# A change to a kernel

A Trainium2 kernel in raw Bass. Each change is traced through the code before it is run; then its result is given, and at the end why.

## The inputs

From the reference program:

~~~python
D_MODEL = 1024
BATCH = 1
SEQ = 1024
DEPTH = 2
DEC_BATCH = 8
DEC_SEQ = 1
PAST_LEN = 2048
PAGE_SIZE = 128
N_MIXERS = 2
N_MLA_LAYERS = (DEPTH + N_MIXERS - 1) // N_MIXERS
N_SWA_LAYERS = DEPTH // N_MIXERS
NORM_EPS = 1e-6
NEG_INF = -1e30
MLA_HEADS = 16
Q_LORA = 512
KV_LORA = 256
QK_NOPE = 128
QK_ROPE = 64
V_HEAD = 128
ROPE_THETA = 10000.0
MLA_QBLOCK = 128
MLA_WIDTH = MLA_HEADS * V_HEAD
MLA_IN = Q_LORA + KV_LORA + QK_ROPE + MLA_WIDTH
MLA_SCALE = 1.0 / math.sqrt(QK_NOPE + QK_ROPE)
SWA_HEADS = 16
SWA_KV_HEADS = 4
SWA_GROUP = SWA_HEADS // SWA_KV_HEADS
SWA_HEAD_DIM = 64
WINDOW = 128
SWA_Q = SWA_HEADS * SWA_HEAD_DIM
SWA_KV = SWA_KV_HEADS * SWA_HEAD_DIM
SWA_IN = 2 * SWA_Q + 2 * SWA_KV
SWA_SCALE = 1.0 / math.sqrt(SWA_HEAD_DIM)
kernel_name = 'hybrid_mla_swa_sink_decoder_step'
_drawn_inputs = setup_inputs
def setup_inputs(seed: int = 0) -> dict:
    key = jax.random.key(seed)
    ks = jax.random.split(key, 24)
    n_pages = PAST_LEN // PAGE_SIZE
    n_used = DEC_BATCH * n_pages
    n_phys = (5 * n_used + 3) // 4
    swa_buf = min(WINDOW, PAST_LEN)
    def nrm(k, shape, scale=1.0):
        return jax.random.normal(k, shape, jnp.float32) * scale
    def gain(k, shape):
        return 1.0 + 0.05 * jax.random.normal(k, shape, jnp.float32)
    perm = jax.random.permutation(ks[0], n_phys)
    page_table = perm[:n_used].reshape(DEC_BATCH, n_pages).astype(jnp.int32)
    return {
        'x_prompt': nrm(ks[1], (BATCH, SEQ, D_MODEL)),
        'x_sample': nrm(ks[2], (DEC_BATCH, DEC_SEQ, D_MODEL)),
        'cache_ckv': nrm(ks[3], (N_MLA_LAYERS, n_phys, PAGE_SIZE, KV_LORA)),
        'cache_kpe': nrm(ks[4], (N_MLA_LAYERS, n_phys, PAGE_SIZE, QK_ROPE)),
        'state_swa_k': nrm(ks[5], (N_SWA_LAYERS, DEC_BATCH, swa_buf, SWA_KV_HEADS, SWA_HEAD_DIM)),
        'state_swa_v': nrm(ks[6], (N_SWA_LAYERS, DEC_BATCH, swa_buf, SWA_KV_HEADS, SWA_HEAD_DIM)),
        'page_table': page_table,
        'pre_norm': gain(ks[7], (DEPTH, D_MODEL)),
        'post_norm': gain(ks[8], (DEPTH, D_MODEL)),
        'mla_w_in': nrm(ks[9], (N_MLA_LAYERS, D_MODEL, MLA_IN), D_MODEL ** -0.5),
        'mla_q_norm': gain(ks[10], (N_MLA_LAYERS, Q_LORA)),
        'mla_w_qb': nrm(ks[11], (N_MLA_LAYERS, Q_LORA, MLA_HEADS, QK_NOPE + QK_ROPE), Q_LORA ** -0.5),
        'mla_kv_norm': gain(ks[12], (N_MLA_LAYERS, KV_LORA)),
        'mla_w_uk': nrm(ks[13], (N_MLA_LAYERS, KV_LORA, MLA_HEADS, QK_NOPE), KV_LORA ** -0.5),
        'mla_w_uv': nrm(ks[14], (N_MLA_LAYERS, KV_LORA, MLA_HEADS, V_HEAD), KV_LORA ** -0.5),
        'mla_w_o': nrm(ks[15], (N_MLA_LAYERS, MLA_WIDTH, D_MODEL), MLA_WIDTH ** -0.5),
        'swa_w_in': nrm(ks[16], (N_SWA_LAYERS, D_MODEL, SWA_IN), D_MODEL ** -0.5),
        'swa_sinks': nrm(ks[17], (N_SWA_LAYERS, SWA_HEADS)),
        'swa_w_o': nrm(ks[18], (N_SWA_LAYERS, SWA_Q, D_MODEL), SWA_Q ** -0.5),
    }
def setup_inputs(seed=0):
    import zlib
    import numpy as np
    out = dict(_drawn_inputs(seed))
    spreads = {}
    factors = {}
    for name, (base, spread) in spreads.items():
        noise = np.random.default_rng([zlib.crc32(name.encode()), seed]).standard_normal(out[name].shape)
        drawn = base * np.exp(spread * noise) if base else spread * noise
        out[name] = __import__('jax').numpy.asarray(drawn.astype(out[name].dtype))
    for name, factor in factors.items():
        out[name] = (out[name] * factor).astype(out[name].dtype)
    return out
~~~

## The kernel

This version passes the check below. Parts that the changes do not touch are left out, as marked.

~~~python
from contextlib import ExitStack
import concourse.bass as bass
from concourse import mybir
P = 128
D = 1024
SEQ, DEC = 1024, 8
TOK = SEQ + DEC
NT = SEQ // P
KT = D // P
CH = TOK // 3
H = 16
QL, KVL, ROPE, NOPE = 512, 256, 64, 128
PAST, PAGE = 2048, 128
NPG = PAST // PAGE
EPS = 1e-6
# ... lines 16 to 39 left out
    def __init__(self, nc, st, tag, sem=None):
        self.tag = tag
        sem = sem or (lambda name: st.enter_context(nc.semaphore(name)))
        self.landed = [sem(f"w_landed{u}_{tag}") for u in range(2)]
        self.rounded, self.split, self.used = sem(f"w_rounded_{tag}"), sem(f"w_split_{tag}"), sem(f"w_used_{tag}")
# ... lines 45 to 49 left out
        self.raw, self.hi, self.lo = tile(0, "raw", F32), tile(1, "hi", R32), tile(2, "lo", R32)
# ... lines 51 to 56 left out
def load_weights(nc, sp, w, tiles, base, n, begun=False):
# ... lines 58 to 76 left out
def split_weights(nc, pool, w, n, first=0):
# ... lines 78 to 80 left out
def job_matmuls(nc, w, slot, ps, bank, xh, xl, k0, start, stop, tiles=range(KT)):
    for k in tiles:
        first, last = start and k == 0, stop and k == KT - 1
        wh, wl = w.hi[:, slot, k * P:(k + 1) * P], w.lo[:, slot, k * P:(k + 1) * P]
        for x, (wt, xt) in enumerate(((wh, xh), (wh, xl), (wl, xh))):
# ... lines 86 to 109 left out
    first = len(jobs)
# ... lines 111 to 134 left out
    before = (kind, x - (2 if kind in ("k", "qn") else 1))
    own = [JOB_NO[j] for j in JOBS if j[:2] == before]
# ... lines 137 to 147 left out
        self.rounded, self.split = st.enter_context(nc.semaphore("b_w_rounded")), st.enter_context(nc.semaphore("b_w_split"))
    def place(self, nc, offset):
        self.at = offset + 4096
        self.raw = nc.alloc_sbuf_tensor_at("b_w_raw", [P, 2, 512], F32, offset=offset)
        self.hi, self.lo = (nc.alloc_sbuf_tensor_at(f"b_w_{n}", [P, UNIT_COLS], R32, offset=offset + 4096 + i * UNIT_COLS * 4)
                            for i, n in enumerate(("hi", "lo")))
# ... lines 154 to 161 left out
    at, cols = unit_slot(unit)
# ... lines 163 to 169 left out
    ps = g.ps
    def sb(name, shape, dt=F32):
        return memory.enter_context(nc.sbuf_tensor(name, shape, dt))
    def sem(name):
        return st.enter_context(nc.semaphore(name))
    z = sb("a_z", [P, N_Z, TOK])
    w = Weights(nc, st, "a").place(nc, memory)
    xh, xl = sb("a_xh", [P, KT, TOK], R32), sb("a_xl", [P, KT, TOK], R32)
# ... lines 178 to 181 left out
    root = sb("a_root", [P, 2, TOK])
    spread = sb("a_spread", [P, TOK])
    stat = sb("a_stat", [P, 2, NT + 1])
    diag = stage[:].rearrange("p v n -> p (v n)")[:, 0:(NT + 1) * P].rearrange("p (t n) -> p t n", n=P)
# ... lines 186 to 189 left out
    x_summed, rooted, inverted, spaced = sem("a_x_summed"), sem("a_rooted"), sem("a_inverted"), sem("a_spaced")
    replicated, s_made = sem("a_replicated"), sem("a_s_made")
# ... lines 192 to 210 left out
        for dst, src in ((g.ident, a["ident"]), (g.cos, a["cos"]), (g.sin, a["sin"])):
# ... lines 212 to 398 left out
        def job(n, slot):
            pe.wait_ge(w.split, n + 1)
            pe.wait_ge(job_read, n - 1)
            job_matmuls(nc, w, slot, ps, 3 * slot, xh, xl, 0, True, True).then_inc(w.used, 1)
# ... lines 403 to 433 left out
def mla_heads(nc, a, g, st, first):
    ps = g.ps
    def sb(name, shape, dt=F32):
        return st.enter_context(nc.sbuf_tensor(name, shape, dt))
    def sem(name):
        return st.enter_context(nc.semaphore(name))
# ... lines 440 to 460 left out
    scored, maxed, exped, inverted, normed = (sem("b_scored"), sem("b_maxed"), sem("b_exped"),
                                              sem("b_inverted"), sem("b_normed"))
# ... lines 463 to 484 left out
        own = mask[:, SEQ - (t + 1) * P:SEQ]
        return own.rearrange("p (b n) -> p b n", b=2) if t == 4 else own
    def prob_of(n, t):
        own = prob[:, n % 4, 0:(t + 1) * P]
# ... lines 489 to 788 left out
        def job(kind, x, c):
            if (kind, x, c) not in JOB_NO:
                return
            n = JOB_NO[(kind, x, c)]
            bank, at = job_bank(n), unit_slot((kind, x))[0]
            pe.wait_ge(w_split, UNIT_NO[(kind, x)] + 1)
            if n >= N_FIRST:
                bank_read(n - 1)
            elif n >= 4:
                bank_read(n - 4)
            if kind in ("qn", "qr"):
                for k in range(4):
                    own = slice(at + k * P, at + (k + 1) * P)
                    for i, (wt, xt) in enumerate(((w_hi, g.cqh), (w_hi, g.cql), (w_lo, g.cqh))):
                        mm = nc.tensor.matmul(ps[:, bank, 0:CH], wt[:, own], xt[:, k, c * CH:(c + 1) * CH],
                                              start=k == 0 and i == 0, stop=k == 3 and i == 2)
            elif kind == "k":
                for k in range(2):
                    own = slice(at + k * P, at + (k + 1) * P)
                    for i, (wt, xt) in enumerate(((w_hi, g.ckvh), (w_hi, g.ckvl), (w_lo, g.ckvh))):
                        mm = nc.tensor.matmul(ps[:, bank, :], wt[:, own], xt[:, k, c * 512:(c + 1) * 512],
                                              start=k == 0 and i == 0, stop=k == 1 and i == 2)
            else:
                for t in range(2):
                    for k in range(2):
                        own, cols = slice(at + k * 2 * P, at + (k + 1) * 2 * P), slice((2 * c + t) * P, (2 * c + t + 1) * P)
                        for i, (xt, wt) in enumerate(((g.ckvh, w_hi), (g.ckvh, w_lo), (g.ckvl, w_hi))):
                            mm = nc.tensor.matmul(ps[:, bank, t * 2 * P:(t + 1) * 2 * P], xt[:, k, cols], wt[:, own],
                                                  start=k == 0 and i == 0, stop=k == 1 and i == 2)
            mm.then_inc(pj_done, 1)
# ... lines 819 to 930 left out
ROUNDS, QUAD = 2, 4
QPAD = 32
N_TURN = 5
CHUNKS = NPG // 4
# ... lines 935 to 948 left out
def mla_samples(nc, a, g, st, heads, w):
    ps = g.ps
    def at(name, shape, offset, dt=F32):
        return nc.alloc_sbuf_tensor_at(name, shape, dt, offset=g.low + offset)
    def sem(name):
        return st.enter_context(nc.semaphore(name))
    page_bytes = QUAD * NPG * PGW * 4
    first = 8192
# ... lines 957 to 965 left out
    stat = at("c_stat", [P, 12], work + 36896)
# ... lines 967 to 981 left out
    maxed, exped, inverted = sem("c_maxed"), sem("c_exped"), sem("c_inverted")
# ... lines 983 to 1077 left out
        def keep(r, c, s):
            to, src = keep_turned(act, r, c, s)
            nc.scalar.activation(to, src, ACT.Copy).then_inc(act_kept, 1)
# ... lines 1081 to 1129 left out
        for own, to, slots, _, _ in PLACES:
            nc.scalar.activation((g.xo_h if to == "h" else g.xo_l)[:, slots, SEQ:TOK], o_s[:, own, :], ACT.Copy).then_inc(out_hi, 1)
    def vector(dve):
        def keep(r, c, s):
            to, src = keep_turned(dve, r, c, s)
            nc.vector.tensor_copy(to, src).then_inc(dve_kept, 1)
# ... lines 1136 to 1218 left out
        for own, hi_to, hi_slots, lo_to, lo_slots in PLACES:
# ... lines 1220 to 1236 left out
    def turn_rows(pe, r, c, s):
        n = item(r, c, s)
        by_pool = pool_share[r * CHUNKS + c]
        if s == 0:
            pe.wait_ge(page_in[0][r * CHUNKS + c], 16 * 4 * (QUAD - len(by_pool)))
        if s == 2 and by_pool:
            pe.wait_ge(page_in[1][r * CHUNKS + c], 16 * 4 * len(by_pool))
        if n >= 2:
            kept(pe, n - 2)
        for f in range(2):
            for k in range(4):
                mm = nc.tensor.transpose(ps[:, 2 * (n % 2) + f, k * P:(k + 1) * P],
                                         pages[r][:, 4 * c + k, s, f * P:(f + 1) * P], g.ident[:])
        mm.then_inc(rows_turned, 1)
# ... lines 1251 to 1285 left out
        def part(h, wt, x, first=False, last=False):
# ... lines 1287 to 1411 left out
SPLIT = 2 * CH
# ... lines 1413 to 1415 left out
    g.xh = nc.alloc_sbuf_tensor_at("xh", [P, KT, TOK], R32, offset=g.base)
    g.x_raw = nc.alloc_sbuf_tensor_at("x_raw", [P, KT, TOK], F32, offset=g.base)
    def at(name, shape, offset, dt=F32):
        return nc.alloc_sbuf_tensor_at(name, shape, dt, offset=g.base + offset)
    g.xl = at("xl", [P, KT, TOK], 33024, R32)
# ... lines 1421 to 1426 left out
def phase_mla_attention(nc, a, g):
    with ExitStack() as st, ExitStack() as early, ExitStack() as of_first:
        g.table_in, g.qs_kept, g.qs_rope_kept = (st.enter_context(nc.semaphore(n)) for n in ("table_in", "qs_kept", "qs_rope_kept"))
# ... lines 1430 to 1435 left out
        g.mt = nc.alloc_sbuf_tensor_at("mt", [P, KT, TOK], F32, offset=(nc.sbuf_usable_end - KT * TOK * 4) // 64 * 64)
# ... lines 1437 to 1446 left out
        def sem(name):
            return st.enter_context(nc.semaphore(name, num=next(reused)))
# ... lines 1449 to 1497 left out
def out_and_swa_front(nc, a, g, st, w, samples):
    ps = g.ps
# ... lines 1500 to 1502 left out
    def at(name, shape, offset, dt=F32):
        return nc.alloc_sbuf_tensor_at(name, shape, dt, offset=g.base + offset)
    def sem(name):
        num = next(reused, None)
        return st.enter_context(nc.semaphore(name) if num is None else nc.semaphore(name, num=num))
# ... lines 1508 to 1515 left out
    sq_early, sum_early = at("m_sq_early", [P, 2, SPLIT], 156672), at("m_sum_early", [P, SPLIT], 162176)
    raw_more = at("m_raw_more", [P, 2, D], 156672)
    sq_late, sum_late = at("m_sq_late", [P, 3, CH], 164928), at("m_sum_late", [P, CH], 169056)
    h_sum = at("f_sum", [P, TOK], 170432)
    spread = at("f_spread", [P, TOK], 140160)
    stat = at("f_stat", [P, 2, 2 * NT + 2], 113664)
# ... lines 1522 to 1529 left out
    squared_early, summed_early, read_early = sem("m_squared_early"), sem("m_summed_early"), sem("m_read_early")
    squared_late, summed_late, read_late = sem("m_squared_late"), sem("m_summed_late"), sem("m_read_late")
    totals, rooted, inverted, spaced, replicated = (sem("m_totals"), sem("m_rooted"), sem("m_inverted"), sem("m_spaced"),
                                                    sem("m_replicated"))
# ... lines 1534 to 1572 left out
        hi, lo = parts(t)
# ... lines 1574 to 1764 left out
    def tails_stored(eng):
        eng.wait_ge(tail_out, 48)
        eng.wait_ge(g.row_out, 16)
# ... lines 1768 to 1795 left out
    def vector(dve, swa_samples):
        def add_early(j):
            dve.wait_ge(squared_early, j + 1)
            if j >= 2:
                dve.wait_ge(summed_early, j - 1)
            nc.vector.tensor_tensor(sum_early[:], sum_early[:], sq_early[:, j % 2, :], ALU.add).then_inc(summed_early, 1)
        def add_late(j):
            dve.wait_ge(squared_late, j + 1)
            if j >= 2:
                dve.wait_ge(summed_late, j - 1)
            nc.vector.tensor_tensor(sum_late[:], sq_late[:, 0, :] if j == 1 else sum_late[:], sq_late[:, j % 3, :],
                                    ALU.add).then_inc(summed_late, 1)
# ... lines 1808 to 1817 left out
        def to_unit(of, k):
            by = ps[:, 6:8, 0:CH] if of == 0 else ps[:, 7, 0:CH]
            nc.vector.tensor_tensor(halved(of, k), by, halved(of, k), ALU.mult).then_inc(unit, 1)
# ... lines 1821 to 1885 left out
        def scale(n):
# ... lines 1887 to 1892 left out
            own = slice(1 if n == 0 else 0, 3)
# ... lines 1894 to 1929 left out
    def tensor(pe, swa_samples):
        def half_job(t, bank, cs, ks=range(KT)):
            half = t % 2
            for k in ks:
                wh, wl = parts_of(t, k)
                xh, xl = high_of(g, half * KT + k), low_of(g, half * KT + k)
# ... lines 1936 to 1968 left out
        def part(n, k, cs):
            wh, wl = w.hi[:, n, k * P:(k + 1) * P], w.lo[:, n, k * P:(k + 1) * P]
# ... lines 1971 to 2006 left out
        mm.then_inc(w.used, 1)
# ... lines 2008 to 2015 left out
        nc.tensor.matmul(ps[:, 7, :], g.ones[:], diag_last[:, 0:4, :], start=True, stop=True).then_inc(f_replicated, 1)
        nc.tensor.matmul(ps[:, 6, 0:DEC], g.ones[:], diag_last[:, 4, P - DEC:P], start=True, stop=True).then_inc(f_replicated, 1)
# ... lines 2018 to 2022 left out
        mm.then_inc(w.used, 1)
        def job(n, slot):
            split_done(pe, first_f + n)
            job_matmuls(nc, w, slot, ps, 3 * slot, g.xh, g.xl, 0, True, True).then_inc(w.used, 1)
# ... lines 2027 to 2043 left out
    def value_tile(pe, i):
# ... lines 2045 to 2052 left out
        cols = slice(t * P, (t + 1) * P) if t < NT else slice(TOK - P, TOK)
        for k in range(KT):
            kc = slice(k * P, (k + 1) * P)
            for x, (xt, wt) in enumerate(((g.xh, wv_hi), (g.xh, wv_lo), (g.xl, wv_hi))):
                mm = nc.tensor.matmul(ps[:, 6 + i % 2, 0:256], xt[:, k, cols], wt[:, :, kc],
# ... lines 2058 to 2061 left out
    p = Programs(sync, gpsimd, scalar, vector, tensor)
    p.keep_v, p.value_tile, p.all_stored, p.queries_stored, p.gates_stored = keep_v, value_tile, all_stored, queries_stored, gates_stored
    p.gates_scaled, p.gates_done, p.values_done, p.values_made, p.value_made = (gates_scaled, gates_done, values_done, values_made,
# ... lines 2065 to 2070 stand in the diff
        return nc.alloc_sbuf_tensor_at(name, shape, dt, offset=g.base + offset)
    w = Weights(nc, None, "h", sem)
# ... lines 2073 to 2100 stand in the diff
    def split(pool, t):
        hi, lo = parts(t)
        pool.wait_ge(w.landed[t % 2], 16 * (t // 2 + 1))
        nc.gpsimd.tensor_copy(hi, w.raw[:, t % 2, :]).then_inc(w.rounded, 1)
        pool.wait_ge(w.rounded, t + 1)
        nc.gpsimd.tensor_tensor(lo, w.raw[:, t % 2, :], hi.bitcast(F32), ALU.subtract).then_inc(w.split, 1)
    def split_first(pool):
        for t in range(2):
# ... lines 2109 to 2157 stand in the diff
            u = j % 2
            act.wait_ge(w.used, j + 1)
# ... lines 2160 to 2254 stand in the diff
    RING = 3
    def at(name, shape, offset, dt=F32):
        return nc.alloc_sbuf_tensor_at(name, shape, dt, offset=g.base + offset)
    bias = [at(f"s_bias{gp}", [P, 2, R, 256], (191808, 200064)[gp]) for gp in range(2)]
# ... lines 2259 to 2264 left out
    bias_in = [[sem(f"s_bias_in{gp}{ab}") for ab in range(2)] for gp in range(2)]
    q_in = [sem(f"s_q_in{u}") for u in range(RING)]
    gate_in = [sem(f"s_gate_in{u}") for u in range(RING)]
    sunk, scored, biased, exped, inverted, normed = (sem("s_sunk"), sem("s_scored"), sem("s_biased"), sem("s_exped"),
# ... lines 2269 to 2276 left out
        return sum(len(blocks(t)) for gp, t, ab in GROUPS[:n]) + c - blocks(GROUPS[n][1]).start
    def old_blocks(n):
        return sum(GROUPS[k][1] > 0 for k in range(n))
    def sync(sp):
        def load_bias(gp, ab):
            nc.sync.dma_start(bias[gp][:, ab].rearrange("p r k -> p (r k)"),
                              a["swa_bias"][:, (2 * gp + ab) * R * 256:(2 * gp + ab + 1) * R * 256]).then_inc(bias_in[gp][ab], 16)
        def load_q(n):
            gp, t, ab = GROUPS[n]
# ... lines 2286 to 2290 left out
        def load_gate(p):
            gp, t, ab = GROUPS[2 * p]
# ... lines 2293 to 2300 left out
        for ab in range(2):
# ... lines 2302 to 2316 left out
    def gpsimd(pool):
        def sink(n):
            gp, t, ab = GROUPS[n]
# ... lines 2320 to 2322 left out
        def norm(n):
            gp, t, ab = GROUPS[n]
# ... lines 2325 to 2330 left out
        def cut(p):
            gp, t, ab = GROUPS[2 * p]
            rows, cols = slice(gp * R, (gp + 1) * R), slice(t * P, (t + 1) * P)
# ... lines 2334 to 2348 left out
    def scalar(act):
        def exponents(n, heads):
            gp, t, ab = GROUPS[n]
            act.wait_ge(sunk, n + 1)
            for r in heads:
                act.wait_ge(biased, R * n + r + 1)
                cols = slice(keys(t).start, 257)
                nc.scalar.activation(prob[:, n % SC, r, cols], prob[:, n % SC, r, cols], ACT.Exp,
                                     bias=least[:, n % SC, r:r + 1], scale=-1.0,
                                     accum_out=total[:, n % SC, r:r + 1]).then_inc(exped, 1)
# ... lines 2359 to 2365 left out
        def high(p):
            gp, t, ab = GROUPS[2 * p]
            act.wait_ge(gated, p + 1)
            nc.scalar.activation(g.xh[:, gp * R:(gp + 1) * R, t * P:(t + 1) * P], ov[:, p % 2], ACT.Copy).then_inc(y_hi, 1)
# ... lines 2370 to 2392 left out
    def vector(dve):
        def add_bias(n, heads):
            if n >= NG:
# ... lines 2396 to 2402 stand in the diff
                dve.wait_ge(turned, block_no(n - SC, 1) + 1)
            for r in heads:
                hp = (gp * R + r) * 2 + ab
                off = (r % 2) * 256
                nc.vector.tensor_tensor_reduce(prob[:, n % SC, r, keys(t)],
                                               ps[:, 2 * v + r // 2, off + keys(t).start:off + 256],
                                               bias[gp][:, ab, r, keys(t)], 1.0, g.nsinks[:, hp:hp + 1],
                                               ALU.add, ALU.min, least[:, n % SC, r:r + 1]).then_inc(biased, 1)
        def invert(n):
# ... lines 2412 to 2414 left out
            nc.vector.reciprocal(share[:, n % SC, :], total[:, n % SC, :]).then_inc(inverted, 1)
# ... lines 2416 to 2420 left out
        def apply_gate(p):
# ... lines 2422 to 2425 left out
            nc.vector.tensor_tensor(ov[:, p % 2], ps[:, 6 + p % 2, :].rearrange("p (r n) -> p r n", r=R),
                                    gate[:, p % RING], ALU.mult).then_inc(gated, 1)
# ... lines 2428 to 2449 left out
    def tensor(pe):
        def score(n):
            gp, t, ab = GROUPS[n]
# ... lines 2453 to 2460 left out
            for r in range(R):
                off = (r % 2) * 256
# ... lines 2463 to 2466 left out
        def turn(n):
            gp, t, ab = GROUPS[n]
# ... lines 2469 to 2479 left out
        def mix(p):
            gp, t, _ = GROUPS[2 * p]
            if due(p - 1):
                pe.wait_ge(gated, p - 1)
            first = blocks(t).start
            for c in blocks(t):
                pe.wait_ge(pt_act, old_blocks(2 * p + 1) + 1) if c == 0 else pe.wait_ge(pt_dve, 2 * p + 2)
                for ab in range(2):
                    rows, own = slice(ab * 64, ab * 64 + 64), gp * P + ab * 64
# ... lines 2489 to 2508 left out
        for n in range(2, NG - 1):
            if n + 2 < NG:
                score(n + 2)
            if n % 2 == 0:
                mix(n // 2 - 1)
# ... lines 2514 to 2520 stand in the diff
        eng.wait_ge(turned, block_no(NG - 1, 1) + 1)
        eng.wait_ge(mixed, NG // 2)
    def outputs_made(eng, t):
        eng.wait_ge(y_lo, NG // 2 - NT + t + 1)
    def gates_applied(eng):
        eng.wait_ge(gated, NG // 2)
    last.attention_done, last.outputs_made, last.gates_applied, last.samples_made = attention_done, outputs_made, gates_applied, samples.made
    last.tails_stored = front.tails_stored
    front.samples_read = samples.read
    return Programs(sync, gpsimd, scalar, vector, tensor)
def swa_sample_attention(nc, a, g, sem):
    ps = g.ps
    def at(name, shape, offset):
        return nc.alloc_sbuf_tensor_at(name, shape, F32, offset=g.base + offset)
    kst, vs = g.kst, g.vs
    sc_t, sc, pt = at("t_sc_t", [P, P], 113824), at("t_sc", [P, P], 114336), at("t_pt", [P, P], 114848)
    bias = at("t_bias", [P, P], 146336)
    ov = at("t_ov", [P, 8, DEC], 146848)
    sink = at("t_sink", [P, 1], 147104)
    stat = at("t_stat", [P, 6], 147136)
# ... lines 2541 to 2544 left out
    def sync(sp):
        nc.sync.dma_start(bias[:], a["swa_bias_s"]).then_inc(row_in, 16)
# ... lines 2547 to 2552 left out
        for ab in range(2):
            nc.scalar.activation(sc_t[:].rearrange("p (c e) -> p c e", e=2)[:, :, ab],
                                 ps[:, 6 + ab, 0:P].rearrange("p (c e) -> p c e", e=2)[:, :, ab], ACT.Copy).then_inc(s_copied, 1)
    def exponents(act):
        act.wait_ge(chain, 2)
        nc.scalar.activation(sc[:], sc[:], ACT.Exp, bias=stat[:, 0:1], accum_out=stat[:, 1:2])
        nc.scalar.activation(stat[:, 2:3], stat[:, 0:1], ACT.Exp, bias=sink[:]).then_inc(exped, 1)
# ... lines 2560 to 2562 left out
    def high(act):
        act.wait_ge(gated, 2)
        nc.scalar.activation(g.xh[:, :, SEQ:TOK], ov[:], ACT.Copy).then_inc(y_hi, 1)
    def greatest(dve):
        dve.wait_ge(s_turned, 1)
        dve.wait_ge(row_in, 32)
        nc.vector.tensor_tensor(sc[:], ps[:, 6, P:2 * P], bias[:], ALU.add).then_inc(biased, 1)
        dve.wait_ge(biased, 1)
        nc.vector.tensor_reduce(stat[:, 5:6], sc[:], AX.X, ALU.max, negate=True).then_inc(chain, 1)
        dve.wait_ge(chain, 1)
        nc.vector.tensor_scalar(stat[:, 4:5], sink[:], -1.0, None, ALU.mult).then_inc(biased, 1)
        dve.wait_ge(biased, 2)
        nc.vector.tensor_tensor(stat[:, 0:1], stat[:, 5:6], stat[:, 4:5], ALU.min).then_inc(chain, 1)
# ... lines 2576 to 2584 left out
        for ab in range(2):
# ... lines 2586 to 2605 left out
    def read(pe):
# ... lines 2607 to 2624 left out
    p.scores, p.turn_scores, p.turn_prob, p.read, p.mix = scores, turn_scores, turn_prob, read, mix
# ... lines 2626 to 2629 left out
def program(nc, a):
    g = Globals()
    with ExitStack() as ctx:
# ... lines 2633 to 2638 left out
        def sb(st, name, shape, dt=F32):
            return st.enter_context(nc.sbuf_tensor(name, shape, dt))
        def scratch(name, shape, dt=F32):
            return nc.dram_tensor(name, shape, dt, kind="Internal").ap()
        g.ps = ctx.enter_context(nc.psum_tensor("ps", [P, 8, 512], F32))
        g.gate_dram = scratch("gate_scratch", [H, P, SEQ])
        g.o_dram = scratch("o_scratch", [H, P, SEQ])
        g.h1_dram = scratch("h1_scratch", [KT, P, TOK])
# ... lines 2647 to 2649 left out
        g.ident, g.ones = sb(ctx, "ident", [P, P]), sb(ctx, "ones", [P, P])
        g.eps = sb(ctx, "eps", [P, 1])
        g.gains = sb(ctx, "gains", [P, 38])
        with ExitStack() as layer:
# ... lines 2654 to 2658 left out
            with ExitStack() as st:
# ... lines 2660 to 2665 left out
                g.cqh, g.cql = sb(st, "cqh", [P, 4, TOK], R32), sb(st, "cql", [P, 4, TOK], R32)
                g.cq_alias = nc.alloc_sbuf_tensor_at("cq_alias", [P, 8 * TOK], F32, offset=over)
# ... lines 2668 to 2674 stand in the diff
        rows, cols = w.shape
        return w.reshape(rows // D, KT, P, cols // P, P).transpose(3, 0, 2, 1, 4).reshape(-1, P, D)
    def rows(w, k):
        return w.reshape(k, P, -1).transpose(1, 0, 2).reshape(P, -1)
    w_in = x["mla_w_in"][0]
    key, latent = w_in[:, QL + KVL:QL + KVL + ROPE], w_in[:, :QL + KVL]
    swap = np.r_[ROPE // 2:ROPE, 0:ROPE // 2]
    w_in = np.concatenate([latent, key, key[:, swap], w_in[:, QL + KVL + ROPE:]], axis=1)
    heads = np.array([(2 * gp + ab) * 4 + r for gp in range(2) for r in range(4) for ab in range(2)])
    cols = (heads[:, None] * 64 + np.arange(64)[None, :]).reshape(-1)
# ... lines 2685 to 2689 left out
    half = ROPE // 2
# ... lines 2691 to 2699 left out
    bias = np.where((dist >= 0) & (dist < P), slope[:, None, None] * dist, np.float32(1e30)).astype(np.float32)
    bias = bias.reshape(2, 4, 2, P, 2 * P).transpose(3, 0, 2, 1, 4)
# ... lines 2702 to 2705 left out
    return {
# ... lines 2707 to 2710 left out
        "k_w": np.stack([rows(x["mla_w_uk"][0][:, h, :], 2) for h in range(H)]),
        "qn_w": np.stack([rows(w_qb[:, h, :NOPE], 4) for h in range(H)]),
        "qr_w": np.stack([rows(np.concatenate([w_qb[:, e, NOPE + at:NOPE + at + half] for at in (0, half) for e in pair], axis=1), 4) for pair in rope_pairs]),
        "v_w": np.stack([rows(x["mla_w_uv"][0][:, 2 * p:2 * p + 2, :].reshape(KVL, 2 * P), 2) for p in range(H // 2)]),
        "w_uk_turned": x["mla_w_uk"][0].transpose(1, 2, 0),
        "w_uv_heads": np.stack([rows(x["mla_w_uv"][0][:, h, :], 2) for h in range(H)]),
# ... lines 2717 to 2722 stand in the diff
        "cos": np.tile(np.cos(ang), (2, 1)).astype(np.float32), "sin": np.repeat((np.sin(ang) * sign).reshape(2, half, TOK), 2, axis=0).reshape(P, TOK).astype(np.float32),
        "swa_bias": bias.reshape(P, -1),
        "state_kT": old[0].reshape(DEC, P, 2, P).transpose(3, 0, 2, 1), "state_v": old[1].transpose(1, 0, 2),
        "swa_bias_s": np.tile(-slope[:, None] * near[None, :], (DEC, 1)).astype(np.float32),
    }
def kernel(**inputs):
    import numpy as _np
# ... lines 2730 to 2738 left out
    for name, shape in _OUTS:
        a[name] = nc.dram_tensor(f"out_{name}", shape, F32, kind="ExternalOutput").ap()
    program(nc, a)
    r = _run(nc, [arrays], core_ids=[0])
    out = {name: r.results[0][f"out_{name}"] for name, _ in _OUTS}
# ... lines 2744 to 2750 stand in the diff
        _np.concatenate([out["new_k_old"], k_rows[P:, None]], axis=1).reshape(swa),
        _np.concatenate([out["new_v_old"], out["new_v_row"][:, None]], axis=1).reshape(swa))
~~~

## The check

Each version is built for the chip and then run in the instruction-level simulator with its race detector on. The run must end, and the outputs must be finite and agree with the reference within bounds. A version can fail by a data race, a semaphore race, a deadlock, NaN or inf, wrong values, a read of memory that it has not written, or a refusal by the build. The simulator fills memory that was never written with NaN and refuses most reads of bytes that still belong to an earlier tile. The race detector takes semaphore waits and drains, with what follows from them, as order. Queue order serves between TensorE's matmuls and transposes, except in the row-tile case below; on another engine it does not order a compute instruction's write after an earlier compute instruction's read, whatever the distance. It also counts as data races, when nothing orders them, two engines on one PSUM bank and 32-partition quadrant, reads included; two matmuls from different row tiles of one tiling mode into one bank and quadrant; and two Pool instructions in which different Q7 cores both read or both write the same 16 partitions, the cores being counted from each operand's start partition. A wait on an engine's compute instruction covers its earlier compute instructions. Most reads of SBUF or PSUM bytes last written under another tensor's name are refused, padding included.

## Change 1, to the kernel above

~~~diff
--- before.py
+++ after.py
@@ -2065,6 +2065,14 @@
                                                                                 value_made)
     p.weights_split, p.keys_made, p.tails_stored = weights_split, keys_made, tails_stored
     return p
+LATE_ROWS = 2
+EARLY_AT = LATE_ROWS * P
+N_EARLY = TOK - EARLY_AT
+CE = N_EARLY // 2
+PIECES = ((2, 3, 4, 5), (0, 1), (6, 7))
+PIECE_BANKS = ((4, 5, 3), (0, 1, 5))
+TURN_BANKS = ((2, 4), (6, 7))
+FEATURES = (2, 3, 4, 5, 0, 1, 6, 7)
 def out_last(nc, a, g, sem):
     ps = g.ps
     def at(name, shape, offset, dt=F32):
@@ -2073,28 +2081,36 @@
     w.raw = at("w_raw_h", [P, 2, D], 66048)
     w.hi, w.lo = at("w_hi_h", [P, KT - 2, D], 74240, R32), at("w_lo_h", [P, KT - 2, D], 98816, R32)
     first_hi, first_lo = at("w_first_hi_h", [P, 2, D], 149952, R32), at("w_first_lo_h", [P, 2, D], 158144, R32)
-    early = g.x_raw
-    late = at("y_late", [P, KT, CH], 123392)
-    sq_early, sq_late = at("y_sq_early", [P, 2, SPLIT], 166336), at("y_sq_late", [P, KT, CH], 134400)
-    sum_early, sum_late = at("y_sum_early", [P, SPLIT], 145408), at("y_sum_late", [P, CH], 148160)
-    root = at("y_root", [P, SPLIT], 171840)
-    diag = at("y_diag", [P, 3, P], 74240)
-    stat = at("y_stat", [P, 2, 3], 174592)
-    mt = g.mt
-    read_early, read_late = sem("y_read_early"), sem("y_read_late")
-    squared_early, summed_early = sem("y_squared_early"), sem("y_summed_early")
-    squared_late, summed_late = sem("y_squared_late"), sem("y_summed_late")
-    totals_early, rooted_early, inverted_early = sem("y_totals_early"), sem("y_rooted_early"), sem("y_inverted_early")
-    totals_late, rooted_late, inverted_late = sem("y_totals_late"), sem("y_rooted_late"), sem("y_inverted_late")
-    spaced, replicated = sem("y_spaced"), sem("y_replicated")
-    early_in, late_in = sem("y_early_in"), sem("y_late_in")
-    unit_early, made_early = sem("y_unit_early"), sem("y_made_early")
-    unit_late, made_late, made_pool = sem("y_unit_late"), sem("y_made_late"), sem("y_made_pool")
+    late = at("y_late", [P, KT, EARLY_AT], 66048)
+    early = at("y_early", [P, KT, N_EARLY], 123392)
+    sq_early, sum_early = at("y_sq_early", [P, 2, N_EARLY], 166336), at("y_sum_early", [P, N_EARLY], 172544)
+    sq_rows = at("y_sq_rows", [P, D], 166336)
+    z_early = at("y_z_early", [P, KT, N_EARLY], 176928)
+    rows = at("y_rows", [P, LATE_ROWS, D], 201760)
+    stat = at("y_stat", [P, 2, KT - 1], 175680)
+    row_stat = at("y_row_stat", [P, LATE_ROWS, 8], 175744)
+    diag = g.x_raw[:, 0:KT - 1, EARLY_AT:EARLY_AT + P]
+    gain = at("y_xl_raw", [P, KT, TOK], 33024)[:, :, EARLY_AT:EARLY_AT + P]
+    early_tiles = tuple(range(0, N_EARLY - P, P)) + (N_EARLY - P,)
+    spread = ps[:, 6:8, :].rearrange("p b n -> p (b n)")[:, 0:N_EARLY]
+    read_early, squared_early, summed_early = sem("y_read_early"), sem("y_squared_early"), sem("y_summed_early")
+    totals, rooted, inverted, spaced, replicated = (sem("y_totals"), sem("y_rooted"), sem("y_inverted"), sem("y_spaced"),
+                                                    sem("y_replicated"))
+    early_in, late_in, gain_in = sem("y_early_in"), sem("y_late_in"), sem("y_gain_in")
+    unit_early, made_early, made_pool = sem("y_unit_early"), sem("y_made_early"), sem("y_made_pool")
+    rows_done, squared_rows, added_rows = sem("y_rows_done"), sem("y_squared_rows"), sem("y_added_rows")
+    rooted_rows, inverted_rows = sem("y_rooted_rows"), sem("y_inverted_rows")
+    gained, turned_rows, made_rows = sem("y_gained"), sem("y_turned_rows"), sem("y_made_rows")
     stored = sem("y_stored")
-    by_pool = 4
+    by_pool = (1, 3, 5, 7)
     p = Programs(None, None, None, None, None)
     def parts(t):
         return (first_hi[:, t, :], first_lo[:, t, :]) if t < 2 else (w.hi[:, t - 2, :], w.lo[:, t - 2, :])
+    def moving(own, k):
+        kc = slice(k * P, (k + 1) * P)
+        if own[0] < 2:
+            return first_hi[:, own[0]:own[-1] + 1, kc], first_lo[:, own[0]:own[-1] + 1, kc]
+        return w.hi[:, own[0] - 2:own[-1] - 1, kc], w.lo[:, own[0] - 2:own[-1] - 1, kc]
     def load_first(sp):
         for t in range(2):
             load_tile(nc, sp, w, a["w_tiles"], B_SO, 0, t)
@@ -2109,49 +2125,53 @@
             split(pool, t)
     def first_split(eng):
         eng.wait_ge(w.split, 2)
-    def job(j, bank, cs, ks=range(KT)):
+    def job(j, bank, ks=range(KT)):
         for k in ks:
             wh, wl = (x[:, k * P:(k + 1) * P] for x in parts(j))
             for x, (wt, xt) in enumerate(((wh, g.xh), (wh, g.xl), (wl, g.xh))):
-                for i, c in enumerate(cs):
-                    mm = nc.tensor.matmul(ps[:, bank + i, 0:CH], wt, xt[:, k, c * CH:(c + 1) * CH],
+                for c in range(2):
+                    cols = slice(EARLY_AT + c * CE, EARLY_AT + (c + 1) * CE)
+                    mm = nc.tensor.matmul(ps[:, bank + c, 0:CE], wt, xt[:, k, cols],
                                           start=k == 0 and x == 0, stop=k == KT - 1 and x == 2)
         if ks[-1] == KT - 1:
             mm.then_inc(w.used, 1)
     def first_half(pe):
         first_split(pe)
-        job(0, 0, (0, 1), range(KT // 2))
+        job(0, 0, range(KT // 2))
     def second_half(pe):
-        job(0, 0, (0, 1), range(KT // 2, KT))
+        job(0, 0, range(KT // 2, KT))
     def sync(sp):
         p.attention_done(sp)
         for t in range(2, KT):
             load_tile(nc, sp, w, a["w_tiles"], B_SO, t // 2, t % 2)
+        p.tails_stored(sp)
         for k in range(KT):
-            nc.sync.dma_start(late[:, k, :], g.h1_dram[k][:, SPLIT:TOK]).then_inc(late_in, 16)
+            nc.sync.dma_start(early[:, k, :], g.h1_dram[k][:, EARLY_AT:TOK]).then_inc(early_in, 16)
+        sp.wait_ge(w.split, KT)
+        for k in range(KT):
+            nc.sync.dma_start(late[:, k, :], g.h1_dram[k][:, 0:EARLY_AT]).then_inc(late_in, 16)
         sp.wait_ge(w.used, KT)
+        nc.sync.dma_start(gain, a["last_gain"].rearrange("p (k n) -> p k n", k=KT)).then_inc(gain_in, 16)
         for k in range(KT):
-            nc.sync.dma_start(early[:, k, 0:SPLIT], g.h1_dram[k][:, 0:SPLIT]).then_inc(early_in, 16)
-        for k in range(KT):
-            sp.wait_ge(made_early, k + 1)
-            nc.sync.dma_start(a["y_turned"][k][:, 0:SPLIT], early[:, k, 0:SPLIT]).then_inc(stored, 16)
-        for k in range(KT):
-            sp.wait_ge(made_pool, k + 1) if k < by_pool else sp.wait_ge(made_late, k - by_pool + 1)
-            nc.sync.dma_start(a["y_turned"][k][:, SPLIT:TOK], late[:, k, :]).then_inc(stored, 16)
-        sp.wait_ge(stored, 32 * KT)
+            sp.wait_ge(made_pool if k in by_pool else made_early, k // 2 + 1)
+            nc.sync.dma_start(a["y_turned"][k], early[:, k, :]).then_inc(stored, 16)
+        for i in range(LATE_ROWS):
+            for half in range(2):
+                own = slice(half * 512, (half + 1) * 512)
+                sp.wait_ge(made_rows, 2 * i + half + 1)
+                nc.sync.dma_start(a["y_rows"][i][:, own], rows[:, i, own]).then_inc(stored, 16)
+        sp.wait_ge(stored, 16 * (KT + 2 * LATE_ROWS))
     def gpsimd(pool):
         p.attention_done(pool)
         p.gates_applied(pool)
         p.outputs_made(pool, NT - 1)
         for t in range(2, KT):
             split(pool, t)
-        for k in range(by_pool):
-            pool.wait_ge(unit_late, k + 1)
-            pool.wait_ge(late_in, 16 * KT)
-            nc.gpsimd.tensor_tensor(late[:, k, :], late[:, k, :], mt[:, k, SPLIT:TOK], ALU.add).then_inc(made_pool, 1)
+        pool.wait_ge(early_in, 16 * KT)
+        for k in by_pool:
+            pool.wait_ge(unit_early, k + 1)
+            nc.gpsimd.tensor_tensor(early[:, k, :], early[:, k, :], z_early[:, k, :], ALU.add).then_inc(made_pool, 1)
     def scalar(act):
-        def keep(j, own, src, read):
-            nc.scalar.activation(own, src, ACT.Copy, scale=g.gains[:, 30 + j:31 + j]).then_inc(read, 1)
         p.attention_done(act)
         p.tails_stored(act)
         for j in range(KT):
@@ -2160,95 +2180,119 @@
             if j >= 2:
                 act.wait_ge(summed_early, j - 1)
             to = sum_early[:] if j == 0 else sq_early[:, u, :]
-            src = ps[:, 2 * u:2 * u + 2, 0:CH]
+            src = ps[:, 2 * u:2 * u + 2, 0:CE]
             nc.scalar.activation(to.rearrange("p (c n) -> p c n", c=2), src, ACT.Square).then_inc(squared_early, 1)
-            keep(j, mt[:, j, 0:SPLIT].rearrange("p (c n) -> p c n", c=2), src, read_early)
-        for j in range(KT):
-            act.wait_ge(w.used, KT + j + 1)
-            src = ps[:, 4 + j % 2, 0:CH]
-            nc.scalar.activation(sq_late[:, j, :], src, ACT.Square).then_inc(squared_late, 1)
-            keep(j, mt[:, j, SPLIT:TOK], src, read_late)
-            if j == 0:
-                act.wait_ge(totals_early, 2)
-                nc.scalar.activation(root[:].rearrange("p (c n) -> p c n", c=2), ps[:, 6:8, 0:CH], ACT.Sqrt,
-                                     scale=1.0 / D, bias=g.eps[:]).then_inc(rooted_early, 1)
-        act.wait_ge(totals_late, 1)
-        nc.scalar.activation(stat[:, 0, :], ps[:, 6, 0:3], ACT.Sqrt, scale=1.0 / D, bias=g.eps[:]).then_inc(rooted_late, 1)
+            nc.scalar.activation(z_early[:, j, :].rearrange("p (c n) -> p c n", c=2), src, ACT.Copy,
+                                 scale=g.gains[:, 30 + j:31 + j]).then_inc(read_early, 1)
+        act.wait_ge(totals, 1)
+        nc.scalar.activation(stat[:, 0, :], ps[:, 7, 0:KT - 1], ACT.Sqrt, scale=1.0 / D, bias=g.eps[:]).then_inc(rooted, 1)
+        for i in range(LATE_ROWS):
+            for n, own in enumerate(PIECES):
+                act.wait_ge(rows_done, 3 * i + n + 1)
+                first, width = FEATURES.index(own[0]) * P, len(own) * P
+                nc.scalar.activation(sq_rows[:, first:first + width], ps[:, PIECE_BANKS[i][n], 0:width], ACT.Square, scale=D ** -0.5,
+                                     accum_out=row_stat[:, i, n:n + 1]).then_inc(squared_rows, 1)
+            act.wait_ge(added_rows, i + 1)
+            act.wait_ge(squared_rows, 3 * (i + 1))
+            nc.scalar.activation(row_stat[:, i, 4:5], row_stat[:, i, 2:3], ACT.Sqrt, bias=row_stat[:, i, 3:4]).then_inc(rooted_rows, 1)
     def vector(dve):
         for j in range(1, KT):
             dve.wait_ge(squared_early, j + 1)
             if j >= 2:
                 dve.wait_ge(summed_early, j - 1)
             nc.vector.tensor_tensor(sum_early[:], sum_early[:], sq_early[:, j % 2, :], ALU.add).then_inc(summed_early, 1)
-        def add_late(j):
-            dve.wait_ge(squared_late, j + 1)
-            if j >= 2:
-                dve.wait_ge(summed_late, j - 1)
-            nc.vector.tensor_tensor(sum_late[:], sq_late[:, 0, :] if j == 1 else sum_late[:], sq_late[:, j, :],
-                                    ALU.add).then_inc(summed_late, 1)
-        dve.wait_ge(rooted_early, 1)
-        nc.vector.reciprocal(root[:], root[:]).then_inc(inverted_early, 1)
-        dve.wait_ge(inverted_early, 1)
+        dve.wait_ge(rooted, 1)
+        nc.vector.reciprocal(stat[:, 1, :], stat[:, 0, :]).then_inc(inverted, 1)
+        dve.wait_ge(inverted, 1)
+        dve.wait_ge(w.used, KT)
+        nc.vector.tensor_tensor(diag, g.ident[:].unsqueeze(1).to_broadcast([P, KT - 1, P]),
+                                stat[:, 1, :].unsqueeze(2).to_broadcast([P, KT - 1, P]), ALU.mult).then_inc(spaced, 1)
+        def gain_piece(i, n):
+            first, width = FEATURES.index(PIECES[n][0]), len(PIECES[n]) * P
+            dve.wait_ge(squared_rows, 3 * i + n + 1)
+            nc.vector.tensor_tensor(rows[:, i, first * P:first * P + width].rearrange("p (k n) -> p k n", n=P),
+                                    ps[:, PIECE_BANKS[i][n], 0:width].rearrange("p (k n) -> p k n", n=P),
+                                    gain[:, first:first + len(PIECES[n]), :], ALU.mult).then_inc(gained, 1)
+        def add_squares(i):
+            dve.wait_ge(squared_rows, 3 * i + 2)
+            nc.vector.scalar_tensor_tensor(out=row_stat[:, i, 3:4], in0=row_stat[:, i, 0:1], scalar=EPS, in1=row_stat[:, i, 1:2],
+                                           op0=ALU.add, op1=ALU.add).then_inc(added_rows, 1)
+        def finish(i):
+            dve.wait_ge(rooted_rows, i + 1)
+            nc.vector.reciprocal(row_stat[:, i, 5:6], row_stat[:, i, 4:5]).then_inc(inverted_rows, 1)
+            dve.wait_ge(inverted_rows, i + 1)
+            dve.wait_ge(turned_rows, i + 1)
+            dve.wait_ge(gained, 3 * (i + 1))
+            for half in range(2):
+                own = slice(half * 512, (half + 1) * 512)
+                nc.vector.scalar_tensor_tensor(out=rows[:, i, own], in0=rows[:, i, own], scalar=row_stat[:, i, 5:6],
+                                               in1=ps[:, TURN_BANKS[i][half], :], op0=ALU.mult, op1=ALU.add).then_inc(made_rows, 1)
+        def to_unit(k):
+            nc.vector.tensor_tensor(z_early[:, k, :], spread, z_early[:, k, :], ALU.mult).then_inc(unit_early, 1)
+        def add_early(k):
+            dve.wait_ge(unit_early, k + 1)
+            nc.vector.tensor_tensor(early[:, k, :], early[:, k, :], z_early[:, k, :], ALU.add).then_inc(made_early, 1)
+        dve.wait_ge(replicated, 1)
         dve.wait_ge(read_early, KT)
         dve.wait_ge(early_in, 16 * KT)
-        for k in range(KT):
-            nc.vector.tensor_tensor(mt[:, k, 0:SPLIT], mt[:, k, 0:SPLIT], root[:], ALU.mult).then_inc(unit_early, 1)
-            if k:
-                dve.wait_ge(unit_early, k)
-                nc.vector.tensor_tensor(early[:, k - 1, 0:SPLIT], early[:, k - 1, 0:SPLIT], mt[:, k - 1, 0:SPLIT],
-                                        ALU.add).then_inc(made_early, 1)
-            if 2 <= k < KT - 1:
-                add_late(k - 1)
-        dve.wait_ge(unit_early, KT)
-        nc.vector.tensor_tensor(early[:, KT - 1, 0:SPLIT], early[:, KT - 1, 0:SPLIT], mt[:, KT - 1, 0:SPLIT],
-                                ALU.add).then_inc(made_early, 1)
-        add_late(KT - 2)
-        add_late(KT - 1)
-        dve.wait_ge(rooted_late, 1)
-        nc.vector.reciprocal(stat[:, 1, :], stat[:, 0, :]).then_inc(inverted_late, 1)
-        dve.wait_ge(inverted_late, 1)
-        dve.wait_ge(w.used, 2 * KT)
-        nc.vector.tensor_tensor(diag[:], g.ident[:].unsqueeze(1).to_broadcast([P, 3, P]),
-                                stat[:, 1, :].unsqueeze(2).to_broadcast([P, 3, P]), ALU.mult).then_inc(spaced, 1)
-        dve.wait_ge(replicated, 1)
-        dve.wait_ge(read_late, KT)
-        for k in range(KT):
-            nc.vector.tensor_tensor(mt[:, k, SPLIT:TOK], ps[:, 7, 0:CH], mt[:, k, SPLIT:TOK], ALU.mult).then_inc(unit_late, 1)
-        dve.wait_ge(late_in, 16 * KT)
-        for k in range(by_pool, KT):
-            dve.wait_ge(unit_late, k + 1)
-            nc.vector.tensor_tensor(late[:, k, :], late[:, k, :], mt[:, k, SPLIT:TOK], ALU.add).then_inc(made_late, 1)
+        to_unit(0), to_unit(1), add_early(0)
+        to_unit(2), to_unit(3), add_early(2)
+        dve.wait_ge(gain_in, 16)
+        gain_piece(0, 0), gain_piece(0, 1), add_squares(0)
+        to_unit(4), to_unit(5), add_early(4)
+        gain_piece(0, 2)
+        to_unit(6), to_unit(7), add_early(6)
+        finish(0)
+        gain_piece(1, 0), gain_piece(1, 1), add_squares(1)
+        gain_piece(1, 2)
+        finish(1)
     def tensor(pe):
+        def row_piece(i, n, ks=range(KT)):
+            own, toks = PIECES[n], slice(i * P, (i + 1) * P)
+            for k in ks:
+                wh, wl = moving(own, k)
+                for x, (xt, wt) in enumerate(((g.xh, wh), (g.xh, wl), (g.xl, wh))):
+                    mm = nc.tensor.matmul(ps[:, PIECE_BANKS[i][n], 0:len(own) * P], xt[:, k, toks], wt,
+                                          start=k == 0 and x == 0, stop=k == KT - 1 and x == 2)
+            if ks[-1] == KT - 1:
+                mm.then_inc(rows_done, 1)
+        def turn_rows(i):
+            for n, k in enumerate(FEATURES):
+                mm = nc.tensor.transpose(ps[:, TURN_BANKS[i][n // 4], n % 4 * P:(n % 4 + 1) * P], late[:, k, i * P:(i + 1) * P], g.ident[:])
+            mm.then_inc(turned_rows, 1)
         for j in range(1, KT):
             pe.wait_ge(w.split, j + 1)
             if j >= 2:
                 pe.wait_ge(read_early, j - 1)
-            job(j, 2 * (j % 2), (0, 1))
+            job(j, 2 * (j % 2))
         p.outputs_made(pe, NT - 1)
-        p.samples_made(pe)
-        for j in range(KT):
-            if j >= 2:
-                pe.wait_ge(read_late, j - 1)
-            job(j, 4 + j % 2, (2,))
-            if j == 0:
-                pe.wait_ge(summed_early, KT - 1)
-                for c in range(2):
-                    nc.tensor.matmul(ps[:, 6 + c, 0:CH], g.ones[:], sum_early[:, c * CH:(c + 1) * CH],
-                                     start=True, stop=True).then_inc(totals_early, 1)
-        pe.wait_ge(rooted_early, 1)
-        pe.wait_ge(summed_late, KT - 1)
-        for t, col in enumerate((0, P, CH - P)):
-            mm = nc.tensor.matmul(ps[:, 6, t:t + 1], sum_late[:, col:col + P], g.ones[:, 0:1], start=True, stop=True)
-        mm.then_inc(totals_late, 1)
+        row_piece(0, 0, range(4))
+        pe.wait_ge(summed_early, KT - 1)
+        for n, col in enumerate(early_tiles):
+            mm = nc.tensor.matmul(ps[:, 7, n:n + 1], sum_early[:, col:col + P], g.ones[:, 0:1], start=True, stop=True)
+        mm.then_inc(totals, 1)
+        row_piece(0, 0, range(4, KT))
         pe.wait_ge(spaced, 1)
-        nc.tensor.matmul(ps[:, 7, 0:2 * P], g.ones[:], diag[:, 0:2, :].rearrange("p t n -> p (t n)"), start=True, stop=True)
-        nc.tensor.matmul(ps[:, 7, 2 * P:CH], g.ones[:], diag[:, 2, 3 * P - CH:P], start=True, stop=True).then_inc(replicated, 1)
+        pe.wait_ge(rooted, 1)
+        nc.tensor.matmul(ps[:, 6, :], g.ones[:], diag[:, 0:4, :], start=True, stop=True)
+        nc.tensor.matmul(ps[:, 7, 0:2 * P], g.ones[:], diag[:, 4:6, :], start=True, stop=True)
+        nc.tensor.matmul(ps[:, 7, 2 * P:2 * P + DEC], g.ones[:], diag[:, 6, P - DEC:P], start=True, stop=True).then_inc(replicated, 1)
+        row_piece(0, 1), row_piece(0, 2)
+        pe.wait_ge(read_early, KT)
+        pe.wait_ge(late_in, 16 * KT)
+        pe.wait_ge(gained, 2)
+        turn_rows(0)
+        for n in range(3):
+            row_piece(1, n)
+        pe.wait_ge(unit_early, KT)
+        turn_rows(1)
     p.sync, p.gpsimd, p.scalar, p.vector, p.tensor = sync, gpsimd, scalar, vector, tensor
     p.load_first, p.split_first, p.first_split, p.first_half, p.second_half = load_first, split_first, first_split, first_half, second_half
     return p
 def swa_attention(nc, a, g, sem, front, samples, last):
     ps = g.ps
-    GROUPS = [(gp, t, ab) for gp in range(2) for t in range(NT) for ab in range(2)]
+    T_ORDER = (tuple(range(NT)), tuple(range(LATE_ROWS, NT)) + tuple(range(LATE_ROWS)))
+    GROUPS = [(gp, t, ab) for gp in range(2) for t in T_ORDER[gp] for ab in range(2)]
     NG = len(GROUPS)
     R = 4
     SC = 4
@@ -2396,7 +2440,7 @@
                 return
             gp, t, ab = GROUPS[n]
             v = n % 2
-            if t == 0:
+            if n % (2 * NT) < 2:
                 dve.wait_ge(bias_in[gp][ab], 16)
             dve.wait_ge(scored, n + 1)
             if due(n - SC + 1):
@@ -2514,7 +2558,7 @@
             turn(n)
         last.first_half(pe)
         turn(NG - 1)
-        outputs_made(pe, SPLIT // P)
+        outputs_made(pe, NT - LATE_ROWS - 1)
         last.second_half(pe)
         mix(NG // 2 - 1)
     def attention_done(eng):
@@ -2668,7 +2712,7 @@
                 g.ckvh, g.ckvl = sb(st, "ckvh", [P, 2, SEQ], R32), sb(st, "ckvl", [P, 2, SEQ], R32)
                 g.hw.place(nc, nc.sbuf_base)
                 phase_mla_attention(nc, a, g)
-_OUTS = [("y_turned", (KT, P, TOK)), ("new_ckv", (2, P, TOK)), ("new_kpe", (ROPE, TOK)), ("new_k_tail", (2, P, P + DEC)), ("new_v_tail", (P, 256)),
+_OUTS = [("y_turned", (KT, P, N_EARLY)), ("y_rows", (LATE_ROWS, P, D)), ("new_ckv", (2, P, TOK)), ("new_kpe", (ROPE, TOK)), ("new_k_tail", (2, P, P + DEC)), ("new_v_tail", (P, 256)),
          ("new_v_row", (DEC, 256)), ("new_k_old", (DEC, P - 1, 256)), ("new_v_old", (DEC, P - 1, 256))]
 def layouts(np, x):
     def tiles(w):
@@ -2717,6 +2761,7 @@
         "gains": np.concatenate([x["pre_norm"][0].reshape(KT, P).T, x["pre_norm"][1].reshape(KT, P).T,
                                  x["mla_q_norm"][0].reshape(4, P).T, x["mla_kv_norm"][0].reshape(2, P).T,
                                  x["post_norm"][0].reshape(KT, P).T, x["post_norm"][1].reshape(KT, P).T], axis=1),
+        "last_gain": np.repeat(x["post_norm"][1].reshape(KT, P)[list(FEATURES)].reshape(1, D), P, axis=0),
         "sinks": np.repeat(sinks[None, :], P, axis=0), "sinks_s": np.tile(sinks, DEC)[:, None],
         "ident": np.eye(P, dtype=np.float32),
         "mask": np.where(q + SEQ - P >= np.arange(SEQ)[None, :], 0, 1e30).astype(np.float32),
@@ -2744,7 +2789,9 @@
     k_rows = out["new_k_tail"].transpose(2, 0, 1).reshape(P + DEC, 256)
     swa = (1, -1, P, 4, 64)
     ckv, kpe = out["new_ckv"].reshape(KVL, TOK).T, out["new_kpe"].T
-    y = out["y_turned"].reshape(D, TOK).T
+    back = [FEATURES.index(k) for k in range(KT)]
+    late = out["y_rows"].reshape(EARLY_AT, KT, P)[:, back].reshape(EARLY_AT, D)
+    y = _np.concatenate([late, out["y_turned"].reshape(D, N_EARLY).T])
     return (y[:SEQ].reshape(1, SEQ, D), y[SEQ:].reshape(DEC, 1, D), ckv[:SEQ].reshape(1, 1, SEQ, KVL), kpe[:SEQ].reshape(1, 1, SEQ, ROPE),
             ckv[SEQ:].reshape(1, DEC, 1, KVL), kpe[SEQ:].reshape(1, DEC, 1, ROPE),
         k_rows[:P].reshape(swa), out["new_v_tail"].reshape(swa),
~~~

### Trace

1. The hunks, in order.
 - Constants: `EARLY_AT` = 256, `N_EARLY` = 776, `CE` = 388, the piece and bank tables, and the feature order (2,3,4,5,0,1,6,7).
 - `out_last` tiles: `late`, `early`, `sq_early`, `sum_early`, `sq_rows`, `z_early`, `rows`, `stat`, `row_stat`, plus `diag` over `g.x_raw` and `gain` over xl's bytes. 23 semaphores replace 22.
 - `job`: columns 256..1031 in two 388-wide banks.
 - sync, gpsimd, scalar, vector, tensor: tokens 256.. stay feature-major; tokens 0..255 are computed row-major.
 - `swa_attention`: gp 1 visits t = 2..7, 0, 1. `add_bias` waits at n%16 < 2. `outputs_made(pe, 5)`.
 - Outputs, `last_gain` and host reassembly follow.

2. Space, relative to `g.base`.
 - `late` is 66048+8192 = 74240, exactly `w.raw`.
 - `early` is 123392+24832 = 148224, below `first_hi` at 149952; `first_lo` ends at 166336.
 - `sq_early` runs 166336..172544, `sum_early` to 175648, `stat` 175680..175736, `row_stat` 175744..175808.
 - `z_early` runs 176928..201760 and `rows` ends at 209952.
 - `z_early` plus `rows` is 24832+8192 = 33024 bytes, the size of `g.mt`, which sat at the top of SBUF. If `g.mt` began at 176928, the end matches. That base is left out, but the sizes fit it exactly.

3. Does `late` overwrite raw weights still being read? `sp.wait_ge(w.split, KT)` precedes it, and each `split` ends with the subtraction that reads raw. Closed by that wait.

4. Does the `early` DMA overwrite attention tiles or the sample `ov` (146848..147104)? It follows `attention_done`, `tails_stored` and six `load_tile` calls. The Pool splits tile 2 only after `gates_applied` and `outputs_made(pool, NT - 1)`. Two raw slots mean that loading tile 7 needs an earlier split, but `load_tile`'s wait is left out. Given that wait, all gate and `y_lo` work precedes the DMA.

5. Early matmuls. `outputs_made(pe, NT - LATE_ROWS - 1)` gives 16-8+5+1 = 14 increments of `y_lo`. With the new order, pairs 0..7 are gp 0 and 8..13 are gp 1 at t = 2..7. `second_half` reads k = 4..7, columns 256..1023: exactly those. `first_half` reads k = 0..3, gp 0, behind `w.split` at 2. A wait covers the Pool's earlier instructions; the place of `split_first` on the Pool is left out.

6. Job 0 now reads sample columns 1024..1031 too, and `p.samples_made(pe)` is gone. Are those columns written? The sample pieces run through callbacks taken by the front (`def vector(dve, swa_samples)`) and by `swa_attention` (`samples`). `high` writes `g.xh[:, :, SEQ:TOK]`; a VectorE pass must make xl from it. If that pass precedes gatings that `mix` waits for on `gated`, those waits cover it. In the passing code `sum_early` (145408..148160) lay over the sample `ov`, and ScalarE wrote it after job 0 with no `samples_made` wait of its own. That requires the samples to be finished by ScalarE's waits there, `attention_done` and job 0's `w.used` among them. The exact place is left out; no printed line shows a fault.

7. Group order.
 - `add_bias` fires at n = 0, 1, 16, 17: both halves of each gp, first use.
 - `old_blocks` and `block_no` sum over `GROUPS`, so t = 0 at n = 28..31 is counted properly.
 - `mix` takes `old_blocks(2 * p + 1) + 1` only for c == 0.
 - For t = 0 the exponent columns start at `keys(t).start`, so unwritten columns are not used.
 - Waits in the omitted part of `turn` and `score` cannot be checked.

8. PSUM on early jobs. Job j uses banks 2(j%2) and the next. Job 2 waits `read_early` 1, the copy following the square on ScalarE. Job 7 waits 6. Width 388 is below 512. ScalarE reads `[P, 2, 388]` into a 776-wide view. Closed.

9. Totals. `early_tiles` is 0,128,...,640 (640 < 648) and 648: seven, matching `KT - 1`. They go to bank 7 while row piece (0,0) is open in bank 4; `first_mm` clears only its own bank. Bank 7's last reader, the gating, is covered by `outputs_made(pe, NT - 1)`.

10. Spread. DVE writes `diag` into `x_raw` columns 256..383 after `w.used` 8; remaining matmuls read columns 0..255. It is written and read under one name. PE waits `spaced` and `rooted` before bank 7 is rewritten. The final 8 columns use tile 648's columns 120..127, tokens 768..775. The 776-column spread is filled in full: 512+256+8. `gain`'s DMA also waits `w.used` 8 and takes xl columns 256..383 only.

11. Row pieces. `moving((2,3,4,5))` gives `w.hi[:, 0:4]`, `(6,7)` gives 4:6, `(0,1)` the first tiles. The product is tokens by features; widths are 512, 256, 256.
 - Piece (0,2) writes bank 3 before the printed `read_early` wait of 8. Is job 7's read still running? `pe.wait_ge(rooted, 1)` came earlier, and that Sqrt follows all eight copies on ScalarE. A wait covers earlier instructions: closed.
 - Bank 4 is reused by `turn_rows(0)` after `gained` 2; bank 5 by piece (1,2) after the same wait, each gain following its square.
 - Banks 0, 1, 2 are covered by `read_early` 8.
 - Banks 6 and 7 wait `unit_early` 8, the last spread reads.
 No engine pair meets on one bank.

12. Row statistics. Squares with scale D**-0.5 accumulate mean parts. DVE forms part0+part1+EPS after two squares, and ScalarE takes Sqrt(part2 + that) after `added_rows` and three squares. `sq_rows` overlays `sq_early`, whose last DVE read precedes `totals`; the row-1 squares follow the wait on row 0's three. `finish` waits the reciprocal, turns and gains; it has one PSUM tensor input, which the Trainium skill's PSUM page permits.

13. Can it block? DVE: replicated, units 0..3, `gain_in`, gains (0,0),(0,1). PE issues (0,1),(0,2) before waiting `gained` 2. ScalarE waits `added_rows` 1, given before unit 4. DVE reaches unit 7 before `finish(0)`; PE needs `unit_early` 8 only for `turn_rows(1)`. Sync needs no y store before issuing gain. No cycle.

14. Counts and output. Odd k go to the Pool, even k to DVE; k//2+1 runs 1..4 on both. Stores: 8+4, times 16 = 192, as waited. Feature order agrees in rows, gain and transposes; `back` undoes it. Rows 0..255 precede 776 others.

15. ScalarE's j = 0, 1 writes at 172544..175648 and 176928..183136 come after `attention_done` and its own `high` work. A late Pool read of the attention `ov` there would race; that address is left out.

16. The riskiest access is the sample columns in job 0, closed as far as printed by `mix`'s waits on `gated` and VectorE's order. The second is the attention `ov` address, a possible data race. Every printed bank, count and layout closes, so a pass is forecast.

Verdict before the run: it passes the check (chance of passing: 77 in 100).

### Result

The version passed the check.

## Why change 1 passed

A near version failed with a data race:

~~~text
PsumBankConflict: PSUM bank conflict (core 0): Activation READ(ps) and the earlier PE WRITE(ps) both use PSUM bank 5, partitions 0-31, and nothing orders them: the earlier instruction is PE instruction #10040 and engine Activation is only synchronized with PE instructions through #10021.
Prior Instruction I-20144 :  PE Matmult out=[dt.float32@ps_set+2816:[[4096, 128], [1, 256]]] in=[dt.float32r@w_hi_h_118_set+4864:[[6144, 128], [1024, 2], [1, 128]], dt.float32r@xh_53_set+6192:[[8256, 128], [1, 128]]] start_tensor_calc=False stop_tensor_calc=False tile_size=(128, 128) tile_position=(0, 0) 
[cut]
~~~

From that version to this one (the hunks that bear on the fault; 3 others are left out):

~~~diff
--- before.py
+++ after.py
@@ -2070,5 +2070,7 @@
 N_EARLY = TOK - EARLY_AT
 CE = N_EARLY // 2
-PIECES = (((2, 3, 4, 5), 0, 0), ((0, 1), 1, 0), ((6, 7), 1, 2 * P))
+PIECES = ((2, 3, 4, 5), (0, 1), (6, 7))
+PIECE_BANKS = ((4, 5, 3), (0, 1, 5))
+TURN_BANKS = ((2, 4), (6, 7))
 FEATURES = (2, 3, 4, 5, 0, 1, 6, 7)
 def out_last(nc, a, g, sem):
@@ -2188,8 +2188,8 @@
         nc.scalar.activation(stat[:, 0, :], ps[:, 7, 0:KT - 1], ACT.Sqrt, scale=1.0 / D, bias=g.eps[:]).then_inc(rooted, 1)
         for i in range(LATE_ROWS):
-            for n, (own, bank, off) in enumerate(PIECES):
+            for n, own in enumerate(PIECES):
                 act.wait_ge(rows_done, 3 * i + n + 1)
-                width = len(own) * P
-                nc.scalar.activation(sq_rows[:, 0:width], ps[:, row_banks(i) + bank, off:off + width], ACT.Square, scale=D ** -0.5,
+                first, width = FEATURES.index(own[0]) * P, len(own) * P
+                nc.scalar.activation(sq_rows[:, first:first + width], ps[:, PIECE_BANKS[i][n], 0:width], ACT.Square, scale=D ** -0.5,
                                      accum_out=row_stat[:, i, n:n + 1]).then_inc(squared_rows, 1)
             act.wait_ge(added_rows, i + 1)
@@ -2209,10 +2209,9 @@
                                 stat[:, 1, :].unsqueeze(2).to_broadcast([P, KT - 1, P]), ALU.mult).then_inc(spaced, 1)
         def gain_piece(i, n):
-            own, bank, off = PIECES[n]
-            dve.wait_ge(rows_done, 3 * i + n + 1)
-            at, first = bank * 512 + off, (bank * 512 + off) // P
-            nc.vector.tensor_tensor(rows[:, i, at:at + len(own) * P].rearrange("p (k n) -> p k n", n=P),
-                                    ps[:, row_banks(i) + bank, off:off + len(own) * P].rearrange("p (k n) -> p k n", n=P),
-                                    gain[:, first:first + len(own), :], ALU.mult).then_inc(gained, 1)
+            first, width = FEATURES.index(PIECES[n][0]), len(PIECES[n]) * P
+            dve.wait_ge(squared_rows, 3 * i + n + 1)
+            nc.vector.tensor_tensor(rows[:, i, first * P:first * P + width].rearrange("p (k n) -> p k n", n=P),
+                                    ps[:, PIECE_BANKS[i][n], 0:width].rearrange("p (k n) -> p k n", n=P),
+                                    gain[:, first:first + len(PIECES[n]), :], ALU.mult).then_inc(gained, 1)
         def add_squares(i):
             dve.wait_ge(squared_rows, 3 * i + 2)
@@ -2250,17 +2249,15 @@
     def tensor(pe):
         def row_piece(i, n, ks=range(KT)):
-            own, bank, off = PIECES[n]
-            toks = slice(i * P, (i + 1) * P)
+            own, toks = PIECES[n], slice(i * P, (i + 1) * P)
             for k in ks:
                 wh, wl = moving(own, k)
                 for x, (xt, wt) in enumerate(((g.xh, wh), (g.xh, wl), (g.xl, wh))):
-                    mm = nc.tensor.matmul(ps[:, row_banks(i) + bank, off:off + len(own) * P], xt[:, k, toks], wt,
+                    mm = nc.tensor.matmul(ps[:, PIECE_BANKS[i][n], 0:len(own) * P], xt[:, k, toks], wt,
                                           start=k == 0 and x == 0, stop=k == KT - 1 and x == 2)
             if ks[-1] == KT - 1:
                 mm.then_inc(rows_done, 1)
         def turn_rows(i):
-            bank = 6 if i else 2
             for n, k in enumerate(FEATURES):
-                mm = nc.tensor.transpose(ps[:, bank + n // 4, n % 4 * P:(n % 4 + 1) * P], late[:, k, i * P:(i + 1) * P], g.ident[:])
+                mm = nc.tensor.transpose(ps[:, TURN_BANKS[i][n // 4], n % 4 * P:(n % 4 + 1) * P], late[:, k, i * P:(i + 1) * P], g.ident[:])
             mm.then_inc(turned_rows, 1)
         for j in range(1, KT):
@@ -2284,4 +2281,5 @@
         pe.wait_ge(read_early, KT)
         pe.wait_ge(late_in, 16 * KT)
+        pe.wait_ge(gained, 2)
         turn_rows(0)
         for n in range(3):
~~~

The easiest break is PE filling one row piece while ScalarE squares the one before it. ScalarE starts at `act.wait_ge(rows_done, 3 * i + n + 1)`, and PE runs `row_piece(0, 1), row_piece(0, 2)` with no wait between them, so overlap is intended. `PIECE_BANKS = ((4, 5, 3), (0, 1, 5))` keeps it legal: pieces (0,1) and (0,2) lie in banks 5 and 3.

The near version put both in bank 5, at offsets 0 and `2 * P`. Its message fits. Output 2816 is 5·512+256. The moving operand at 4864 is slot 4, column 768, and xh at 6192 is 6·1032: feature pair (6, 7), k = 6, first product. If #10021 ends piece (0,1), then 10022+18 = 10040. The ScalarE read is likely the square of piece (0,1), which waited for that piece only.

The check's text gives the rule: two engines may not use one bank and quadrant unordered, even at disjoint columns. The Trainium skill's PSUM page measures that collision on the chip.

`dve.wait_ge(squared_rows, 3 * i + n + 1)` also keeps DVE off the bank ScalarE is reading; the near version waited only on `rows_done` (that clash not run). `pe.wait_ge(gained, 2)` frees banks 4 and 5 for `turn_rows(0)` and piece (1,2).

The trace in hindsight. The forecast was right. Step 11 decided it: bank 4 and 5 reuse behind `gained` 2, gains after squares, bank 3 behind `rooted`. It closed with "No engine pair meets on one bank" but never tested PE writing piece (0,2) during ScalarE's square of (0,1), and step 16 ranked other accesses as riskiest.

Step 7 is false at "t = 0 at n = 28..31": in gp 1, t = 0 is n = 28 and 29, t = 1 is 30 and 31. Step 10 is false at "tokens 768..775": those are early columns, tokens 1024..1031.

Steps 4, 5, 6, 7 and 15 leaned on left-out lines, and step 2 on an inferred `g.mt` base. The pass settles the open doubts on sample columns and the attention `ov` for the simulator.

To carry over. When one engine fills PSUM in pieces while others already drain earlier pieces, check that concurrently live pieces sit in different banks, not merely different columns, and that two draining engines are ordered with each other on a shared bank.
